# A change to a kernel

A Trainium2 kernel in Tile for eight cores. Each change is traced through the code before it is run; then its result is given, and at the end why.

## The inputs

From the reference program:

~~~python
D_MODEL = 1024
BATCH = 1
SEQ = 256
DEPTH = 2
N_MIXERS = 4
D_FF = 2816
BLOCK = 128
LN_EPS = 1e-5
RMS_EPS = 1e-6
NEG = -1e30
SWA_HEADS = 16
SWA_KV_HEADS = 4
SWA_HEAD_DIM = 64
SWA_WINDOW = 128
MLA_HEADS = 16
MLA_Q_LORA = 768
MLA_KV_LORA = 256
MLA_NOPE = 64
MLA_ROPE = 32
MLA_V = 64
ROPE_THETA = 10000.0
DSA_HEADS = 16
DSA_KV_HEADS = 4
DSA_HEAD_DIM = 64
IDX_HEADS = 8
IDX_DIM = 64
IDX_TOPK = 256
SB_HEADS = 16
SB_HEAD_DIM = 64
ALPHA = (2.0 * DEPTH) ** 0.25
BETA = (8.0 * DEPTH) ** -0.25
kernel_name = "interleaved_hybrid_swa_mla_dsa_stickbreak_macaron"
_drawn_inputs = setup_float32
def setup_float32(seed: int = 0) -> dict:
    key = jax.random.key(0)
    ks = iter(jax.random.split(key, 32))
    def dense(shape, fan_in, scale=1.0):
        return jax.random.normal(next(ks), shape, jnp.float32) * (scale * fan_in ** -0.5)
    def gain(shape):
        return 1.0 + 0.02 * jax.random.normal(next(ks), shape, jnp.float32)
    nA, nB, nC, nD = (_n_layers_of(m) for m in range(N_MIXERS))
    D = D_MODEL
    a_in = (SWA_HEADS + 2 * SWA_KV_HEADS) * SWA_HEAD_DIM
    b_in = MLA_Q_LORA + MLA_KV_LORA + MLA_ROPE
    c_in = (DSA_HEADS + 2 * DSA_KV_HEADS) * DSA_HEAD_DIM + IDX_HEADS * IDX_DIM + IDX_DIM + IDX_HEADS
    d_in = 3 * SB_HEADS * SB_HEAD_DIM
    return {
        "x": jax.random.normal(next(ks), (BATCH, SEQ, D), jnp.float32),
        "ffn1_w_gu": dense((DEPTH, D, 2 * D_FF), D),
        "ffn1_w_down": dense((DEPTH, D_FF, D), D_FF, BETA),
        "ffn2_w_gu": dense((DEPTH, D, 2 * D_FF), D),
        "ffn2_w_down": dense((DEPTH, D_FF, D), D_FF, BETA),
        "ln_g": gain((DEPTH, 3, D)),
        "ln_b": 0.02 * jax.random.normal(next(ks), (DEPTH, 3, D), jnp.float32),
        "a_w_in": dense((nA, D, a_in), D),
        "a_sinks": jax.random.normal(next(ks), (nA, SWA_HEADS), jnp.float32),
        "a_w_o": dense((nA, SWA_HEADS * SWA_HEAD_DIM, D), SWA_HEADS * SWA_HEAD_DIM, BETA),
        "b_w_in": dense((nB, D, b_in), D),
        "b_q_norm": gain((nB, MLA_Q_LORA)),
        "b_w_uq": dense((nB, MLA_Q_LORA, MLA_HEADS * (MLA_NOPE + MLA_ROPE)), MLA_Q_LORA),
        "b_kv_norm": gain((nB, MLA_KV_LORA)),
        "b_w_ukv": dense((nB, MLA_KV_LORA, MLA_HEADS * (MLA_NOPE + MLA_V)), MLA_KV_LORA),
        "b_w_o": dense((nB, MLA_HEADS * MLA_V, D), MLA_HEADS * MLA_V, BETA),
        "c_w_in": dense((nC, D, c_in), D),
        "c_w_o": dense((nC, DSA_HEADS * DSA_HEAD_DIM, D), DSA_HEADS * DSA_HEAD_DIM, BETA),
        "d_w_in": dense((nD, D, d_in), D),
        "d_w_o": dense((nD, SB_HEADS * SB_HEAD_DIM, D), SB_HEADS * SB_HEAD_DIM, BETA),
    }
def setup_float32(seed=0):
    import zlib
    import numpy as np
    out = dict(_drawn_inputs(seed))
    spreads = {}
    factors = {'a_sinks': 4.178, 'b_q_norm': 8.0, 'b_kv_norm': 8.0}
    for name, (base, spread) in spreads.items():
        noise = np.random.default_rng([zlib.crc32(name.encode()), seed]).standard_normal(out[name].shape)
        drawn = base * np.exp(spread * noise) if base else spread * noise
        out[name] = __import__('jax').numpy.asarray(drawn.astype(out[name].dtype))
    for name, factor in factors.items():
        out[name] = (out[name] * factor).astype(out[name].dtype)
    return out
def setup_inputs():
    return {k: jnp.asarray(v).astype(jnp.bfloat16) for k, v in setup_float32(0).items()}
~~~

## The kernel

This version passes the check below.

~~~python
import numpy as np
import concourse.bass as bass
from concourse import mybir
BF = mybir.dt.bfloat16
F32 = mybir.dt.float32
I32 = mybir.dt.int32
ALU = mybir.AluOpType
ACT = mybir.ActivationFunctionType
CORES = ("core_a", "core_b", "hbm")
ALPHA = (2.0 * 2) ** 0.25
LN_EPS = 1e-5
RMS_EPS = 1e-6
NEG = -1e30
FS = 352
KT = 8
def input_shard_spec():
    return {
        "ffn1_w_down": (None, CORES, None),
        "ffn2_w_down": (None, CORES, None),
        "a_sinks": (None, CORES),
        "a_w_o": (None, CORES, None),
        "b_w_uq": (None, None, CORES),
        "b_w_ukv": (None, None, CORES),
        "b_w_o": (None, CORES, None),
    }
def _tables():
    f = np.float32
    import ml_dtypes
    b16 = ml_dtypes.bfloat16
    slopes = np.array([2.0 ** (-8.0 * (i + 1) / 16) for i in range(16)], f)
    qi = np.arange(128)[:, None]
    kj = np.arange(256)[None, :]
    dist = qi + 128 - kj
    ok = (dist >= 0) & (dist < 128)
    bias = np.where(ok[None], -slopes[:, None, None] * dist[None].astype(f), f(NEG)).astype(f)
    bias = bias.reshape(8, 2, 128, 256).transpose(0, 2, 1, 3).copy()
    causal = np.where(dist >= 0, f(0), f(NEG)).astype(f)
    sel = np.zeros((8, 128, 16), f)
    for r in range(8):
        sel[r, 16 * r + np.arange(16), np.arange(16)] = 1
    mask = np.zeros((128, 2, 16), f)
    for p in range(128):
        mask[p, 0, p % 16] = 0.25
        mask[p, 1, p % 16] = 1.0
    bfc = np.concatenate([np.eye(128, dtype=f), mask.reshape(128, 32), np.zeros((128, 128), f)], 1)
    for i in range(32):
        bfc[i, 160 + 64 + i] = 1
        bfc[i, 160 + 96 + i] = 1
        bfc[32 + i, 160 + 64 + i] = 1
        bfc[32 + i, 160 + 96 + i] = 1
    pos = np.arange(256, dtype=f)
    inv = (10000.0 ** (-np.arange(0, 32, 2, dtype=f) / f(32))).astype(f)
    ang = pos[:, None] * inv[None]
    cos, sin = np.cos(ang).astype(f), np.sin(ang).astype(f)
    sc = f(96.0 ** -0.5)
    cs = np.full((128, 256), sc, f)
    cs[64:80] = cs[80:96] = cos.T * sc
    cs[96:112] = -sin.T * sc
    cs[112:128] = sin.T * sc
    kr = np.zeros((8, 32, 2, 2, 16), f)
    for r in range(8):
        for h in range(2):
            t = 128 * h + 16 * r + np.arange(16)
            kr[r, 0:16, 0, h] = kr[r, 16:32, 0, h] = cos[t].T
            kr[r, 0:16, 1, h] = -sin[t].T
            kr[r, 16:32, 1, h] = sin[t].T
    fc = np.concatenate([cs, causal], 1)
    return dict(bias=bias.reshape(8 * 128, 512), sel=sel.reshape(8 * 128, 16).astype(b16), bfc=bfc.astype(b16),
                fc=fc, kr=kr.reshape(8 * 32, 64))
def kernel(tc, ins, outs):
    nc = tc.nc
    out = outs[0]
    G = [list(range(8))]
    T = {k: nc.inline_tensor(v, name="tab_" + k) for k, v in _tables().items()}
    pid = nc.sync.partition_id()
    from contextlib import ExitStack
    with ExitStack() as es:
        wp = es.enter_context(tc.sbuf_pool(name="wts", bufs=1))
        ex = es.enter_context(tc.sbuf_pool(name="exch", bufs=1))
        wk = es.enter_context(tc.sbuf_pool(name="work", bufs=2))
        ps = es.enter_context(tc.psum_pool(name="ps", bufs=1))
        def pst(shape, tag, bufs, dt=F32):
            return ps.tile(shape, dt, tag=tag, name=tag, bufs=bufs)
        def wt(shape, name, dt=BF):
            return wp.tile(shape, dt, name=name)
        xs = wt([128, 2, 1024], "xs")
        bfc = wt([128, 288], "bfc")
        ident = bfc[:, 0:128]
        mask = [bfc[:, 128:144], bfc[:, 144:160]]
        emap = bfc[0:64, 160:288]
        selt = wt([128, 16], "selt")
        vecs = wt([104, 128], "vecs")
        gu = [wt([128, KT, 2, FS], f"gu{i}") for i in range(4)]
        dn = [wt([128, 3, 1024], f"dn{i}") for i in range(4)]
        aq = wt([128, KT, 128], "aq")
        ak = wt([128, KT, 2, 64], "ak")
        av = wt([128, KT, 64], "av")
        awo = wt([128, 1024], "awo")
        biasA = wt([128, 2, 256], "biasA", F32)
        sinkb = wt([128, 2], "sinkb")
        fc = wt([128, 512], "fc", F32)
        cs, causal = fc[:, 0:256], fc[:, 256:512]
        krt = wt([32, 2, 2, 16], "krt", F32)
        bw = wt([128, KT, 1088], "bw")
        uqs = wt([128, 6, 192], "uqs")
        ukvs = wt([128, 2, 256], "ukvs")
        bwo = wt([128, 1024], "bwo")
        gate = [None]
        def ld(o, i, eng=None):
            d = (eng or nc.sync).dma_start(out=o, in_=i)
            if gate[0] is not None:
                tc.add_manual_dep(d.ins, gate[0].ins.name, mybir.DependencyInfo(mybir.DependencyClass.Sync, mybir.DependencyReason.DATA), reason="paced load")
        def kp(ap):
            return ap.rearrange("(k p) f -> p k f", p=128)
        def gu_piece(i, c, n):
            l, src = i // 2, ins[("ffn1", "ffn2")[i % 2] + "_w_gu"]
            st = KT // n
            for g in range(2):
                ld(gu[i][:, c * st:(c + 1) * st, g, :], kp(src[l, c * st * 128:(c + 1) * st * 128, bass.ds(pid * FS + g * 8 * FS, FS)]))
        def dn_piece(i, m):
            l, src = i // 2, ins[("ffn1", "ffn2")[i % 2] + "_w_down"]
            M = 128 if m < 2 else 96
            ld(dn[i][0:M, m, :], src[l, 128 * m:128 * m + M, :])
        def L(f, *a):
            return lambda: f(*a)
        kvh = nc.sync.snap(pid // 2)
        aw = ins["a_w_in"]
        loads = {
            "aq": lambda: ld(aq[:], kp(aw[0, :, bass.ds(pid * 128, 128)])),
            "ak": lambda: ld(ak[:, :, 0, :], kp(aw[0, :, bass.ds(kvh * 64 + 1024, 64)])),
            "av": lambda: ld(av[:], kp(aw[0, :, bass.ds(kvh * 64 + 1280, 64)])),
            "awo": lambda: ld(awo[:], ins["a_w_o"][0, :, :]),
            "bias": lambda: ld(biasA[:].rearrange("p h k -> p (h k)"), T["bias"][bass.ds(pid * 128, 128), :]),
            "fc": lambda: ld(fc[:], T["fc"][:, :]),
            "krt": lambda: ld(krt[:].rearrange("p a b c -> p (a b c)"), T["kr"][bass.ds(pid * 32, 32), :]),
            "uq": lambda: ld(uqs[:], kp(ins["b_w_uq"][0, :, :])),
            "ukv": lambda: ld(ukvs[:], kp(ins["b_w_ukv"][0, :, :])),
            "bwo": lambda: ld(bwo[:], ins["b_w_o"][0, :, :]),
        }
        for k in range(KT):
            loads[f"bw{k}"] = L(lambda k: ld(bw[:, k, 0:1056], ins["b_w_in"][0, 128 * k:128 * k + 128, :]), k)
        for i in range(4):
            for c in range(4):
                loads[f"gu{i}.{c}"] = L(gu_piece, i, c, 4)
            for m in range(3):
                loads[f"dn{i}.{m}"] = L(dn_piece, i, m)
        rx2 = [[ex.tile([128, 1024], BF, name=f"rx{s}_{h}") for h in range(2)] for s in range(2)]
        rx = [rx2[s % 2] for s in range(6)]
        agA = [[ex.tile([128, 8, 8, 16], BF, name=f"ag{s}_{h}") for h in range(2)] for s in range(2)]
        agM = [ex.tile([128, 8, 11, 16], BF, name=f"agm_{h}") for h in range(2)]
        ag = [agA[0], agA[1], agA[0], agM, agA[1]]
        fin = [ex.tile([128, 1024], BF, name=f"fin{h}") for h in range(2)]
        pay = []
        for h in range(2):
            p = ex.tile([128, 11, 16], BF, name=f"pay{h}")
            nc.gpsimd.memset(p[:], 0.0)
            pay.append(p)
        onesd = wt([128, 128], "onesd")
        nc.gpsimd.memset(onesd[:], 1.0 / 1024)
        warm = wt([128, 512], "warm")
        nc.vector.memset(warm[:], 0.0)
        ones = wt([128, 128], "ones")
        nc.gpsimd.memset(ones[:], 1.0)
        alphaI = wt([128, 128], "alphaI", F32)
        alltiles = [t[:] for row in [*rx2, *agA, agM, fin] for t in row]
        cc = es.enter_context(tc.collective(replica_groups=G, shared_outs=alltiles, sems=24))
        sem_i = [0]
        def send(dst, src, **pat):
            s = cc.sems[sem_i[0]]
            sem_i[0] += 1
            inc = cc.remote_dma_broadcast_einops(dst[:], src[:], remote_sem=s, **pat)
            cc.wait_inc(s, inc, acquire=[dst[:]])
        for h in range(2):
            ld(xs[:, h, :], ins["x"][0, 128 * h:128 * h + 128, :])
        ld(bfc[:], T["bfc"][:, :], nc.scalar)
        gu_piece(0, 0, 4)
        ld(selt[:], T["sel"][bass.ds(pid * 128, 128), :])
        for c in range(1, 4):
            gu_piece(0, c, 4)
        for m in range(3):
            dn_piece(0, m)
        vT = wt([128, 104], "vT", F32)
        nsink = wt([128, 2], "nsink", F32)
        uq = wt([128, 6, 2, 128], "uq")
        uqv = uqs[:].rearrange("p k (h f) -> p k h f", h=2)
        wkn = wt([128, 2, 2, 128], "wkn")
        ukv4 = ukvs[:].rearrange("p k (h f) -> p k h f", h=2)
        def load_vecs():
            for k, lo, n in (("ln_g", 0, 48), ("ln_b", 48, 48), ("b_q_norm", 96, 6), ("b_kv_norm", 102, 2)):
                v = ins[k][:, :, :] if n == 48 else ins[k][:, :]
                ld(vecs[lo:lo + n, :], v.flatten().rearrange("(a p) -> a p", p=128))
            ld(sinkb[:], ins["a_sinks"][0:1, :].broadcast_to([128, 2]))
        def prep_vecs():
            vps = pst([128, 104], "g", 4, BF)
            nc.tensor.transpose(vps[:], vecs[:], ident[0:104, 0:104])
            nc.scalar.copy(vT[:], vps[:])
            nc.gpsimd.tensor_scalar(nsink[:], sinkb[:], -1.0, None, ALU.mult)
        def prep_swa():
            nc.gpsimd.tensor_copy(ak[:, :, 1, :], ak[:, :, 0, :])
        def prep_mla():
            nc.gpsimd.memset(wkn[:], 0.0)
            nc.gpsimd.tensor_copy(bw[:, :, 1056:1072], bw[:, :, 1040:1056])
            nc.gpsimd.tensor_copy(bw[:, :, 1072:1088], bw[:, :, 1024:1040])
            nc.gpsimd.tensor_copy(wkn[:, :, :, 0:64], ukv4[:, :, :, 0:64])
            nc.gpsimd.tensor_copy(uq[:, :, :, 96:112], uqv[:, :, :, 80:96])
            nc.gpsimd.tensor_copy(uq[:, :, :, 112:128], uqv[:, :, :, 64:80])
            nc.gpsimd.tensor_copy(uq[:, :, :, 0:96], uqv)
        res = [None, None]
        xT = [wt([128, KT, 128], f"xT{h}") for h in range(2)]
        def prologue(h):
            tp = [pst([128, 4, 128], "d", 2, BF) for _ in range(2)]
            for k in range(KT):
                nc.tensor.transpose(tp[k // 4][:, k % 4, :], xs[:, h, 128 * k:128 * k + 128], ident)
            nc.vector.tensor_copy(xT[h][:, 0:4, :], tp[0][:])
            nc.scalar.copy(xT[h][:, 4:8, :], tp[1][:])
        def own_residual(h):
            rp = pst([128, KT, 16], "y", 2)
            for k in range(KT):
                nc.tensor.matmul(rp[:, k, :], lhsT=xs[:, h, 128 * k:128 * k + 128], rhs=selt[:], start=True, stop=True)
            r = wk.tile([128, KT, 16], F32, name=f"res{h}")
            nc.scalar.copy(r[:], rp[:])
            res[h] = r
        first = [None]
        def mm(*a, **k):
            i = nc.tensor.matmul(*a, **k)
            if first[0] is None:
                first[0] = i
            return i
        def partial_out(s, h, pd):
            sb = wk.tile([128, 1024], BF, name=f"part{h}", bufs=1)
            nc.vector.tensor_copy(sb[:, 0:512], pd[0][:])
            nc.scalar.copy(sb[:, 512:1024], pd[1][:])
            residual(h)
            send(rx[s][h], sb, rearrange="R (S a) f -> S (R a) f")
        MS = [128, 128, 96]
        def act_gate(g, m):
            M = MS[m]
            th = wk.tile([128, 128], F32, name="th", bufs=3)
            nc.scalar.activation(th[0:M, :], g, ACT.Tanh, scale=0.5)
            w = wk.tile([128, 128], F32, name="w", bufs=3)
            nc.vector.scalar_tensor_tensor(w[0:M, :], th[0:M, :], 1.0, g, ALU.add, ALU.mult)
            return w
        def act_up(w, u, m):
            ht = wk.tile([128, 128], BF, name="ht", bufs=6)
            nc.vector.tensor_tensor(ht[0:MS[m], :], w[0:MS[m], :], u, ALU.mult)
            return ht
        def ffn(i, s, h, x, k_outer=False):
            hts = []
            def wgu(k, e, m):
                return gu[i][:, k, e, 128 * m:128 * m + MS[m]]
            if k_outer:
                gs = [pst([128, 2, 128], "g", 4) for _ in range(3)]
                for k in range(KT):
                    for m in range(3):
                        for e in range(2):
                            mm(gs[m][0:MS[m], e, :], lhsT=wgu(k, e, m), rhs=x(k), start=(k == 0 and e == 0), stop=(k == KT - 1 and e == 1))
                for m in range(3):
                    w = act_gate(gs[m][0:MS[m], 0, :], m)
                    hts.append(act_up(w, gs[m][0:MS[m], 1, :], m))
                yield
            else:
                for m in range(3):
                    g, u = [pst([128, 128], "g", 4) for _ in range(2)]
                    for k in range(KT):
                        mm(g[0:MS[m], :], lhsT=wgu(k, 0, m), rhs=x(k), start=(k == 0), stop=(k == KT - 1))
                    w = act_gate(g[0:MS[m], :], m)
                    for k in range(KT):
                        mm(u[0:MS[m], :], lhsT=wgu(k, 1, m), rhs=x(k), start=(k == 0), stop=(k == KT - 1))
                    hts.append(act_up(w, u[0:MS[m], :], m))
                    yield
            pd = [pst([128, 512], "d", 2) for _ in range(2)]
            for ms in ((0, 1), (2,)):
                for n in range(2):
                    for m in ms:
                        mm(pd[n][:], lhsT=hts[m][0:MS[m], :], rhs=dn[i][0:MS[m], m, 512 * n:512 * n + 512], start=(m == 0), stop=(m == 2))
            partial_out(s, h, pd)
            yield
        def rsqrt(v, n, between=()):
            between = list(between)
            def t(tag):
                return wk.tile([128, n], F32, name=f"{tag}{n}", bufs=4)
            y, a, b, d, r = [t("nr_" + c) for c in "yabdr"]
            nc.vector.tensor_scalar(y[:].bitcast(I32), v[:].bitcast(I32), -0.5, 1596981248.0, ALU.mult, ALU.add)
            if between:
                between.pop(0)()
            nc.vector.scalar_tensor_tensor(a[:], y[:], 0.668156087398529, y[:], ALU.mult, ALU.mult)
            if between:
                between.pop(0)()
            nc.vector.tensor_tensor(b[:], a[:], v[:], ALU.mult)
            nc.vector.scalar_tensor_tensor(d[:], b[:], -2.078683976856639, b[:], ALU.add, ALU.mult)
            nc.vector.scalar_tensor_tensor(r[:], d[:], 1.9424988349539405, y[:], ALU.add, ALU.mult)
            return r
        ypt = [None, None]
        def residual(h):
            ypt[h] = pst([128, 10, 16], "y", 2)[:]
            mm(ypt[h][:, 0:KT, :].rearrange("p k a -> p (k a)"), lhsT=alphaI[:], rhs=res[h][:].rearrange("p k a -> p (k a)"), start=True, stop=False, skip_group_check=True)
        def reduce_partials(s, h, mk):
            yp = ypt[h]
            for k in range(KT):
                mm(yp[:, k, :], lhsT=rx[s][h][:, 128 * k:128 * k + 128], rhs=mk, start=False, stop=(k == KT - 1), skip_group_check=True)
            yy = wk.tile([128, KT, 2, 16], BF, name="yy")
            nc.vector.tensor_copy(yy[:, :, 0, :], yp[:, 0:KT, :])
            nc.scalar.activation(yy[:, :, 1, :], yp[:, 0:KT, :], ACT.Square)
            return yp, yy
        def normalize(h, yp, yy, li):
            st = yp[:, KT:KT + 2, :]
            for k in range(KT):
                mm(st, lhsT=onesd[:], rhs=yy[:, k, :, :], start=(k == 0), stop=(k == KT - 1))
            msq = wk.tile([128, 16], F32, name="msq")
            nc.scalar.activation(msq[:], st[:, 0, :], ACT.Square)
            mu = wk.tile([128, 1, 16], F32, name="mu")
            nc.scalar.copy(mu[:, 0, :], st[:, 0, :])
            v = wk.tile([128, 16], F32, name="v")
            nc.vector.scalar_tensor_tensor(v[:], st[:, 1, :], LN_EPS, msq[:], ALU.add, ALU.subtract)
            cen = wk.tile([128, KT, 16], F32, name="cen")
            cg = wk.tile([128, KT, 16], F32, name="cg")
            gv = vT[:, 8 * li:8 * li + 8].unsqueeze(2).broadcast_to([128, KT, 16])
            bv = vT[:, 48 + 8 * li:56 + 8 * li].unsqueeze(2).broadcast_to([128, KT, 16])
            rstd = rsqrt(v, 16, (lambda: nc.vector.tensor_tensor(cen[:], yp[:, 0:KT, :], mu[:].broadcast_to([128, KT, 16]), ALU.subtract),
                                 lambda: nc.vector.tensor_tensor(cg[:], cen[:], gv, ALU.mult)))
            xn = wk.tile([128, KT, 16], F32, name="xn")
            nc.vector.tensor_tensor(xn[:], cg[:], rstd[:].unsqueeze(1).broadcast_to([128, KT, 16]), ALU.mult)
            return xn, bv
        def norm_send(s, h, mk, li):
            yp, yy = reduce_partials(s, h, mk)
            yield
            xn, bv = normalize(h, yp, yy, li)
            xb = wk.tile([128, KT, 16], BF, name="xb")
            nc.vector.tensor_tensor(xb[:], xn[:], bv, ALU.add)
            send(ag[s][h], xb, repeat="R p k a -> S p R k a")
            r = wk.tile([128, KT, 16], F32, name=f"res{h}")
            nc.gpsimd.tensor_tensor(r[:], xn[:], bv, ALU.add)
            res[h] = r
            yield
        def norm_mla(s, h, mk, li):
            yp, yy = reduce_partials(s, h, mk)
            yield
            xn, bv = normalize(h, yp, yy, li)
            r = wk.tile([128, KT, 16], F32, name=f"res{h}")
            nc.vector.tensor_tensor(r[:], xn[:], bv, ALU.add)
            res[h] = r
            xo = wk.tile([128, KT, 2, 16], BF, name="xo")
            nc.vector.tensor_copy(xo[:, :, 0, :], r[:])
            nc.vector.tensor_tensor(xo[:, :, 1, :], r[:], xo[:, :, 0, :], ALU.subtract)
            yield
            cp = pst([128, 10, 2, 16], "g", 4)
            for t in range(10):
                c0, M = (128 * t, 128) if t < 8 else (1024 + 32 * (t - 8), 32)
                for k in range(KT):
                    mm(cp[0:M, t], lhsT=bw[:, k, c0:c0 + M], rhs=xo[:, k], start=(k == 0), stop=(k == KT - 1))
            cl = wk.tile([128, 10, 16], F32, name="cl")
            nc.scalar.copy(cl[:, 0:8], cp[:, 0:8, 1, :])
            nc.scalar.copy(cl[0:32, 8:10], cp[0:32, 8:10, 1, :])
            c = wk.tile([128, 10, 16], F32, name="c")
            nc.vector.tensor_tensor(c[:, 0:8], cl[:, 0:8], cp[:, 0:8, 0, :], ALU.add)
            sq = wk.tile([128, KT, 16], BF, name="sq")
            nc.vector.tensor_tensor(sq[:], c[:, 0:8], c[:, 0:8], ALU.mult)
            cgm = wk.tile([128, KT, 16], F32, name="cgm")
            nc.gpsimd.tensor_tensor(cgm[:], c[:, 0:8], vT[:, 96:104].unsqueeze(2).broadcast_to([128, KT, 16]), ALU.mult)
            nc.vector.tensor_tensor(c[0:32, 8:10], cl[0:32, 8:10], cp[0:32, 8:10, 0, :], ALU.add)
            yield
            sp = pst([128, 2, 16], "g", 4)
            for t in range(6):
                mm(sp[:, 0, :], lhsT=ones[:], rhs=sq[:, t, :], start=(t == 0), stop=(t == 5))
            for t in range(6, 8):
                mm(sp[:, 1, :], lhsT=ones[:], rhs=sq[:, t, :], start=(t == 6), stop=(t == 7))
            hr = wk.tile([128, 32], F32, name="hr")
            nc.vector.tensor_scalar(hr[:, 0:16], sp[:, 0, :], 1.0 / 768, RMS_EPS, ALU.mult, ALU.add)
            nc.vector.tensor_scalar(hr[:, 16:32], sp[:, 1, :], 1.0 / 256, RMS_EPS, ALU.mult, ALU.add)
            kr = wk.tile([32, 3, 16], F32, name="kr")
            nc.gpsimd.tensor_tensor(kr[:, 0:2], c[0:32, 8:10], krt[:, :, h, :], ALU.mult)
            nc.gpsimd.tensor_tensor(kr[:, 2], kr[:, 0], kr[:, 1], ALU.add)
            nc.gpsimd.tensor_copy(pay[h][0:32, 10, :], kr[:, 2])
            klo = wk.tile([32, 16], F32, name="klo")
            nc.gpsimd.tensor_tensor(klo[:], kr[:, 2], pay[h][0:32, 10, :], ALU.subtract)
            nc.gpsimd.tensor_copy(pay[h][32:64, 10, :], klo[:])
            rr = rsqrt(hr, 32)
            ckf = wk.tile([128, 2, 16], F32, name="ckf")
            nc.vector.tensor_tensor(ckf[:], cgm[:, 6:8], rr[:, 16:32].unsqueeze(1).broadcast_to([128, 2, 16]), ALU.mult)
            nc.scalar.copy(pay[h][:, 6:8], ckf[:])
            nc.vector.tensor_tensor(pay[h][:, 0:6], cgm[:, 0:6], rr[:, 0:16].unsqueeze(1).broadcast_to([128, 6, 16]), ALU.mult)
            nc.vector.tensor_tensor(pay[h][:, 8:10], ckf[:], pay[h][:, 6:8], ALU.subtract)
            send(ag[s][h], pay[h], repeat="R p k a -> S p R k a")
            yield
        def softmax_pv(h, S, bias, init, V, wo, s, sink):
            nk = h + 1
            P = wk.tile([128, 2, 256], BF, name="P")
            for hd in range(2):
                sb = wk.tile([128, 256], F32, name="sb", bufs=4)
                nm = wk.tile([128, 1], F32, name="nm", bufs=4)
                nc.vector.tensor_tensor_reduce(sb[:, 0:128 * nk], S[hd][:, 0:128 * nk], bias(hd), -1.0, init(hd), ALU.add, ALU.min, nm[:])
                sm = wk.tile([128, 1], F32, name="sm", bufs=4)
                pu = wk.tile([128, 256], BF, name="pu", bufs=4)
                nc.scalar.activation(pu[:, 0:128 * nk], sb[:, 0:128 * nk], ACT.Exp, bias=nm[:], scale=-1.0, accum_out=sm[:])
                if sink:
                    se = wk.tile([128, 1], F32, name="se", bufs=4)
                    nc.scalar.activation(se[:], nsink[:, hd:hd + 1], ACT.Exp, bias=nm[:], scale=-1.0)
                    nc.vector.tensor_tensor(sm[:], sm[:], se[:], ALU.add)
                rc = wk.tile([128, 1], F32, name="rc", bufs=4)
                nc.vector.reciprocal(rc[:], sm[:])
                nc.vector.tensor_scalar(P[:, hd, 0:128 * nk], pu[:, 0:128 * nk], rc[:], None, ALU.mult)
            yield
            pt = [pst([128, nk, 128], "g", 4, BF) for _ in range(2)]
            pts = wk.tile([128, 2, 2, 128], BF, name="pts")
            for hd in range(2):
                for kb in range(nk):
                    nc.tensor.transpose(pt[hd][:, kb, :], P[:, hd, 128 * kb:128 * kb + 128], ident)
            nc.vector.tensor_copy(pts[:, 0, 0:nk, :], pt[0][:])
            nc.scalar.copy(pts[:, 1, 0:nk, :], pt[1][:])
            yield
            op = pst([128, 128], "g", 4)
            for hd in range(2):
                for kb in range(nk):
                    mm(op[64 * hd:64 * hd + 64, :], lhsT=V(kb, hd), rhs=pts[:, hd, kb, :], start=(kb == 0), stop=(kb == nk - 1))
            oT = wk.tile([128, 128], BF, name="oT")
            nc.scalar.copy(oT[:], op[:])
            yield
            pd = [pst([128, 512], "d", 2) for _ in range(2)]
            for n in range(2):
                mm(pd[n][:], lhsT=oT[:], rhs=wo[:, 512 * n:512 * n + 512], start=True, stop=True)
            partial_out(s, h, pd)
            yield
        kTa = wt([128, 256], "kTa")
        Va = wt([128, 2, 64], "Va")
        def swa(s, h, x):
            qk = pst([128, 2, 128], "g", 4)
            for e, w in ((0, aq), (1, ak)):
                for k in range(KT):
                    lw = w[:, k, :] if e == 0 else w[:, k, :, :].rearrange("p d f -> p (d f)")
                    mm(qk[:, e, :], lhsT=lw, rhs=x(k), start=(k == 0), stop=(k == KT - 1))
            qT = wk.tile([128, 128], BF, name="qT")
            nc.scalar.mul(qT[:], qk[:, 0, :], 0.125)
            nc.vector.tensor_copy(kTa[:, 128 * h:128 * h + 128], qk[:, 1, :])
            vtp = pst([64, 128], "g", 4)
            for k in range(KT):
                mm(vtp[:], lhsT=av[:, k, :], rhs=x(k), start=(k == 0), stop=(k == KT - 1))
            vts = wk.tile([64, 128], BF, name="vts")
            nc.scalar.copy(vts[:], vtp[:])
            yield
            nk = h + 1
            S = []
            for hd in range(2):
                sp = pst([128, 256], "g", 4)
                mm(sp[:, 0:128 * nk], lhsT=qT[64 * hd:64 * hd + 64, :], rhs=kTa[64 * hd:64 * hd + 64, 0:128 * nk], start=True, stop=True)
                S.append(sp)
            vp = pst([128, 64], "g", 4, BF)
            nc.tensor.transpose(vp[:], vts[:], ident[0:64, 0:64])
            nc.scalar.copy(Va[:, h, :], vp[:])
            off = 128 * (1 - h)
            yield from softmax_pv(h, S, lambda hd: biasA[:, hd, off:256], lambda hd: nsink[:, hd:hd + 1], lambda kb, hd: Va[:, kb, :], awo, s, True)
        kTb = wt([128, 2, 256], "kTb", F32)
        Vb = wt([128, 2, 128], "Vb")
        def mla(s, h):
            e = ag[s - 1][h]
            kp_ = pst([128, 2, 128], "g", 4)
            for hd in range(2):
                for t in range(4):
                    mm(kp_[:, hd, :], lhsT=wkn[:, t % 2, hd, :], rhs=e[:, :, 6 + t, :], start=(t == 0), stop=False)
                mm(kp_[:, hd, :], lhsT=emap, rhs=e[0:64, :, 10, :], start=False, stop=True)
            nc.scalar.copy(kTb[:, :, 128 * h:128 * h + 128], kp_[:])
            ckv = wk.tile([128, 2, 8, 16], BF, name="ckv")
            for t in range(2):
                nc.vector.tensor_copy(ckv[:, t], e[:, :, 6 + t, :])
            qp = pst([128, 2, 128], "g", 4)
            for hd in range(2):
                for t in range(6):
                    mm(qp[:, hd, :], lhsT=uq[:, t, hd, :], rhs=e[:, :, t, :], start=(t == 0), stop=(t == 5))
            qT = wk.tile([128, 2, 128], F32, name="qTb")
            nc.vector.tensor_tensor(qT[:], qp[:], cs[:, 128 * h:128 * h + 128].unsqueeze(1).broadcast_to([128, 2, 128]), ALU.mult)
            vp = pst([128, 128], "g", 4)
            for t in range(2):
                mm(vp[:], lhsT=ckv[:, t].rearrange("p r a -> p (r a)"), rhs=ukv4[:, t, :, 64:128], start=(t == 0), stop=(t == 1))
            nc.scalar.copy(Vb[:, h, :], vp[:])
            yield
            nk = h + 1
            S = []
            for hd in range(2):
                sp = pst([128, 256], "g", 4)
                mm(sp[:, 0:128 * nk], lhsT=qT[:, hd, :], rhs=kTb[:, hd, 0:128 * nk], start=True, stop=True)
                S.append(sp)
            off = 128 * (1 - h)
            yield from softmax_pv(h, S, lambda hd: causal[:, off:256], lambda hd: 3.0e38, lambda kb, hd: Vb[:, kb, 64 * hd:64 * hd + 64], bwo, s, False)
        def norm_out(s, h, mk, li):
            yp, yy = reduce_partials(s, h, mk)
            yield
            xn, bv = normalize(h, yp, yy, li)
            xb = wk.tile([128, KT, 16], BF, name="xb")
            nc.vector.tensor_tensor(xb[:], xn[:], bv, ALU.add)
            yield
            fp = pst([16, 1024], "g", 4, BF)
            for k in range(KT):
                nc.tensor.transpose(fp[:, 128 * k:128 * k + 128], xb[:, k, :], ident)
            fo = wk.tile([16, 1024], BF, name="fo")
            nc.vector.tensor_copy(fo[:, 0:512], fp[:, 0:512])
            nc.scalar.copy(fo[:, 512:1024], fp[:, 512:1024])
            send(fin[h], fo, repeat="R a f -> S (R a) f")
            nc.sync.dma_start(out=out[0, 128 * h:128 * h + 128, :], in_=fin[h][:])
            yield
        def program(h):
            x = [lambda k: xT[h][:, k, :]] + [(lambda k, s=s: ag[s][h][:, :, k, :]) for s in range(5)]
            yield from ffn(0, 0, h, x[0], k_outer=(h == 0))
            yield from norm_send(0, h, mask[0], 0)
            yield from swa(1, h, x[1])
            yield from norm_send(1, h, mask[1], 1)
            yield from ffn(1, 2, h, x[2])
            yield from norm_send(2, h, mask[0], 2)
            yield from ffn(2, 3, h, x[3])
            yield from norm_mla(3, h, mask[0], 3)
            yield from mla(4, h)
            yield from norm_send(4, h, mask[1], 4)
            yield from ffn(3, 5, h, x[5])
            yield from norm_out(5, h, mask[0], 5)
        plan = """
        A:GU0 prep_vecs B:F0 A:D
        B:F1 B:F2 A:R aq ak av prep_swa A:S
        B:D awo bias
        A:Q gu1.0 gu1.1
        B:R gu1.2 gu1.3
        A:SC B:S dn1.0
        A:PT A:PV A:WO
        B:Q dn1.1 dn1.2 gu2.0
        A:R gu2.1 gu2.2
        B:SC A:S gu2.3
        B:PT B:PV B:WO
        A:F0 B:R dn2.0 dn2.1 dn2.2
        A:F1 B:S A:F2 A:D
        B:F0 A:R bw0 bw1 bw2 bw3
        B:F1 A:S B:F2 B:D
        A:F0 B:R bw4 bw5 bw6 bw7
        A:F1 B:S A:F2 A:D
        B:F0 A:R uq ukv fc krt prep_mla
        B:F1 A:S B:F2 A:C B:D A:C2 bwo
        A:KQ gu3.0 gu3.1
        B:R A:SC B:S A:PT A:PV A:WO B:C gu3.2 gu3.3
        B:C2 A:R dn3.0 dn3.1 dn3.2
        A:S B:KQ B:SC A:F0 B:PT B:PV B:WO A:F1 A:F2
        B:R A:D B:S
        B:F0 A:R B:F1 A:S B:F2 A:O B:D B:R B:S B:O
        """
        progs = {"A": program(0), "B": program(1)}
        preps = {"prep_vecs": prep_vecs, "prep_swa": prep_swa, "prep_mla": prep_mla}
        ET = mybir.EngineType
        with tc.manual_schedule(engines={ET.PE, ET.SP}):
            wu = pst([128, 512], "g", 4)
            for _ in range(14):
                nc.tensor.matmul(wu[:], lhsT=onesd[:], rhs=warm[:], start=True, stop=True)
            prologue(0)
            prologue(1)
            own_residual(0)
            own_residual(1)
            load_vecs()
            nc.vector.tensor_scalar(alphaI[:], ident, ALPHA, None, ALU.mult)
            for w in plan.split():
                if ":" in w:
                    first[0] = None
                    next(progs[w[0]])
                    if first[0] is not None:
                        gate[0] = first[0]
                elif w in preps:
                    preps[w]()
                else:
                    loads[w]()
            for p in progs.values():
                assert next(p, "end") == "end"
~~~

## The check

Each version is built for the chip and then run in the instruction-level simulator with its race detector on. The run must end, and the outputs must be finite and agree with the reference within bounds. A version can fail by a data race, a semaphore race, a deadlock, NaN or inf, wrong values, a read of memory that it has not written, or a refusal by the build. The simulator fills memory that was never written with NaN and refuses most reads of bytes that still belong to an earlier tile. Tile gives a tile its slot at its first write; tiles of one tag take their slots in the order in which the code first writes them, while other ready work may be reordered; a deadlock over slots is found when the kernel is built.

## Change 1, to the kernel above

~~~diff
--- before.py
+++ after.py
@@ -161,7 +161,7 @@
         nc.vector.memset(warm[:], 0.0)
         ones = wt([128, 128], "ones")
         nc.gpsimd.memset(ones[:], 1.0)
-        alphaI = wt([128, 128], "alphaI", F32)
+        bva = wt([128, 48], "bva", F32)
         alltiles = [t[:] for row in [*rx2, *agA, agM, fin] for t in row]
         cc = es.enter_context(tc.collective(replica_groups=G, shared_outs=alltiles, sems=24))
         sem_i = [0]
@@ -194,6 +194,7 @@
             vps = pst([128, 104], "g", 4, BF)
             nc.tensor.transpose(vps[:], vecs[:], ident[0:104, 0:104])
             nc.scalar.copy(vT[:], vps[:])
+            nc.gpsimd.tensor_scalar(bva[:], vT[:, 48:96], ALPHA, None, ALU.mult)
             nc.gpsimd.tensor_scalar(nsink[:], sinkb[:], -1.0, None, ALU.mult)
         def prep_swa():
             nc.gpsimd.tensor_copy(ak[:, :, 1, :], ak[:, :, 0, :])
@@ -217,8 +218,9 @@
             rp = pst([128, KT, 16], "y", 2)
             for k in range(KT):
                 nc.tensor.matmul(rp[:, k, :], lhsT=xs[:, h, 128 * k:128 * k + 128], rhs=selt[:], start=True, stop=True)
-            r = wk.tile([128, KT, 16], F32, name=f"res{h}")
-            nc.scalar.copy(r[:], rp[:])
+            r = wk.tile([128, 2, KT, 16], BF, name=f"res{h}")
+            nc.scalar.mul(r[:, 0], rp[:], ALPHA)
+            nc.vector.scalar_tensor_tensor(r[:, 1], rp[:], ALPHA, r[:, 0], ALU.mult, ALU.subtract)
             res[h] = r
         first = [None]
         def mm(*a, **k):
@@ -230,7 +232,6 @@
             sb = wk.tile([128, 1024], BF, name=f"part{h}", bufs=1)
             nc.vector.tensor_copy(sb[:, 0:512], pd[0][:])
             nc.scalar.copy(sb[:, 512:1024], pd[1][:])
-            residual(h)
             send(rx[s][h], sb, rearrange="R (S a) f -> S (R a) f")
         MS = [128, 128, 96]
         def act_gate(g, m):
@@ -254,18 +255,22 @@
                     for m in range(3):
                         for e in range(2):
                             mm(gs[m][0:MS[m], e, :], lhsT=wgu(k, e, m), rhs=x(k), start=(k == 0 and e == 0), stop=(k == KT - 1 and e == 1))
+                yield
+                ws = [act_gate(gs[m][0:MS[m], 0, :], m) for m in range(3)]
                 for m in range(3):
-                    w = act_gate(gs[m][0:MS[m], 0, :], m)
-                    hts.append(act_up(w, gs[m][0:MS[m], 1, :], m))
+                    hts.append(act_up(ws[m], gs[m][0:MS[m], 1, :], m))
                 yield
             else:
                 for m in range(3):
                     g, u = [pst([128, 128], "g", 4) for _ in range(2)]
                     for k in range(KT):
                         mm(g[0:MS[m], :], lhsT=wgu(k, 0, m), rhs=x(k), start=(k == 0), stop=(k == KT - 1))
-                    w = act_gate(g[0:MS[m], :], m)
                     for k in range(KT):
                         mm(u[0:MS[m], :], lhsT=wgu(k, 1, m), rhs=x(k), start=(k == 0), stop=(k == KT - 1))
+                    yield
+                    w = act_gate(g[0:MS[m], :], m)
+                    if m == 2:
+                        yield
                     hts.append(act_up(w, u[0:MS[m], :], m))
                     yield
             pd = [pst([128, 512], "d", 2) for _ in range(2)]
@@ -273,39 +278,37 @@
                 for n in range(2):
                     for m in ms:
                         mm(pd[n][:], lhsT=hts[m][0:MS[m], :], rhs=dn[i][0:MS[m], m, 512 * n:512 * n + 512], start=(m == 0), stop=(m == 2))
+            yield
             partial_out(s, h, pd)
             yield
-        def rsqrt(v, n, between=()):
-            between = list(between)
-            def t(tag):
-                return wk.tile([128, n], F32, name=f"{tag}{n}", bufs=4)
-            y, a, b, d, r = [t("nr_" + c) for c in "yabdr"]
+        def rsqrt_tiles(n):
+            return [wk.tile([128, n], F32, name=f"nr_{c}{n}", bufs=4) for c in "yabdr"]
+        def rsqrt_head(v, y, a):
             nc.vector.tensor_scalar(y[:].bitcast(I32), v[:].bitcast(I32), -0.5, 1596981248.0, ALU.mult, ALU.add)
-            if between:
-                between.pop(0)()
             nc.vector.scalar_tensor_tensor(a[:], y[:], 0.668156087398529, y[:], ALU.mult, ALU.mult)
-            if between:
-                between.pop(0)()
-            nc.vector.tensor_tensor(b[:], a[:], v[:], ALU.mult)
+        def rsqrt_tail(y, b, d, r):
             nc.vector.scalar_tensor_tensor(d[:], b[:], -2.078683976856639, b[:], ALU.add, ALU.mult)
             nc.vector.scalar_tensor_tensor(r[:], d[:], 1.9424988349539405, y[:], ALU.add, ALU.mult)
-            return r
         ypt = [None, None]
         def residual(h):
             ypt[h] = pst([128, 10, 16], "y", 2)[:]
-            mm(ypt[h][:, 0:KT, :].rearrange("p k a -> p (k a)"), lhsT=alphaI[:], rhs=res[h][:].rearrange("p k a -> p (k a)"), start=True, stop=False, skip_group_check=True)
+            for e in range(2):
+                mm(ypt[h][:, 0:KT, :].rearrange("p k a -> p (k a)"), lhsT=ident, rhs=res[h][:, e].rearrange("p k a -> p (k a)"), start=(e == 0), stop=False, skip_group_check=True)
         def reduce_partials(s, h, mk):
+            residual(h)
             yp = ypt[h]
             for k in range(KT):
                 mm(yp[:, k, :], lhsT=rx[s][h][:, 128 * k:128 * k + 128], rhs=mk, start=False, stop=(k == KT - 1), skip_group_check=True)
+            return yp
+        def normalize(yp, li):
             yy = wk.tile([128, KT, 2, 16], BF, name="yy")
             nc.vector.tensor_copy(yy[:, :, 0, :], yp[:, 0:KT, :])
             nc.scalar.activation(yy[:, :, 1, :], yp[:, 0:KT, :], ACT.Square)
-            return yp, yy
-        def normalize(h, yp, yy, li):
+            yield
             st = yp[:, KT:KT + 2, :]
             for k in range(KT):
                 mm(st, lhsT=onesd[:], rhs=yy[:, k, :, :], start=(k == 0), stop=(k == KT - 1))
+            yield
             msq = wk.tile([128, 16], F32, name="msq")
             nc.scalar.activation(msq[:], st[:, 0, :], ACT.Square)
             mu = wk.tile([128, 1, 16], F32, name="mu")
@@ -316,29 +319,44 @@
             cg = wk.tile([128, KT, 16], F32, name="cg")
             gv = vT[:, 8 * li:8 * li + 8].unsqueeze(2).broadcast_to([128, KT, 16])
             bv = vT[:, 48 + 8 * li:56 + 8 * li].unsqueeze(2).broadcast_to([128, KT, 16])
-            rstd = rsqrt(v, 16, (lambda: nc.vector.tensor_tensor(cen[:], yp[:, 0:KT, :], mu[:].broadcast_to([128, KT, 16]), ALU.subtract),
-                                 lambda: nc.vector.tensor_tensor(cg[:], cen[:], gv, ALU.mult)))
+            y, a, b, d, r = rsqrt_tiles(16)
+            rsqrt_head(v, y, a)
+            nc.vector.tensor_tensor(cen[:], yp[:, 0:KT, :], mu[:].broadcast_to([128, KT, 16]), ALU.subtract)
+            nc.vector.tensor_tensor(b[:], a[:], v[:], ALU.mult)
+            nc.vector.tensor_tensor(cg[:], cen[:], gv, ALU.mult)
+            yield
+            rsqrt_tail(y, b, d, r)
+            yield
             xn = wk.tile([128, KT, 16], F32, name="xn")
-            nc.vector.tensor_tensor(xn[:], cg[:], rstd[:].unsqueeze(1).broadcast_to([128, KT, 16]), ALU.mult)
+            nc.vector.tensor_tensor(xn[:], cg[:], r[:].unsqueeze(1).broadcast_to([128, KT, 16]), ALU.mult)
             return xn, bv
+        def split_res(h, ra):
+            r = wk.tile([128, 2, KT, 16], BF, name=f"res{h}")
+            nc.gpsimd.tensor_copy(r[:, 0], ra[:])
+            nc.gpsimd.tensor_tensor(r[:, 1], ra[:], r[:, 0], ALU.subtract)
+            res[h] = r
         def norm_send(s, h, mk, li):
-            yp, yy = reduce_partials(s, h, mk)
-            yield
-            xn, bv = normalize(h, yp, yy, li)
+            yp = reduce_partials(s, h, mk)
+            yield
+            xn, bv = yield from normalize(yp, li)
             xb = wk.tile([128, KT, 16], BF, name="xb")
             nc.vector.tensor_tensor(xb[:], xn[:], bv, ALU.add)
             send(ag[s][h], xb, repeat="R p k a -> S p R k a")
-            r = wk.tile([128, KT, 16], F32, name=f"res{h}")
-            nc.gpsimd.tensor_tensor(r[:], xn[:], bv, ALU.add)
-            res[h] = r
+            xa = wk.tile([128, KT, 16], F32, name="xa")
+            nc.gpsimd.tensor_scalar(xa[:], xn[:], ALPHA, None, ALU.mult)
+            ra = wk.tile([128, KT, 16], F32, name="ra")
+            nc.gpsimd.tensor_tensor(ra[:], xa[:], bva[:, 8 * li:8 * li + 8].unsqueeze(2).broadcast_to([128, KT, 16]), ALU.add)
+            split_res(h, ra)
             yield
         def norm_mla(s, h, mk, li):
-            yp, yy = reduce_partials(s, h, mk)
-            yield
-            xn, bv = normalize(h, yp, yy, li)
-            r = wk.tile([128, KT, 16], F32, name=f"res{h}")
+            yp = reduce_partials(s, h, mk)
+            yield
+            xn, bv = yield from normalize(yp, li)
+            r = wk.tile([128, KT, 16], F32, name="rf")
             nc.vector.tensor_tensor(r[:], xn[:], bv, ALU.add)
-            res[h] = r
+            ra = wk.tile([128, KT, 16], F32, name="ra")
+            nc.gpsimd.tensor_scalar(ra[:], r[:], ALPHA, None, ALU.mult)
+            split_res(h, ra)
             xo = wk.tile([128, KT, 2, 16], BF, name="xo")
             nc.vector.tensor_copy(xo[:, :, 0, :], r[:])
             nc.vector.tensor_tensor(xo[:, :, 1, :], r[:], xo[:, :, 0, :], ALU.subtract)
@@ -348,6 +366,7 @@
                 c0, M = (128 * t, 128) if t < 8 else (1024 + 32 * (t - 8), 32)
                 for k in range(KT):
                     mm(cp[0:M, t], lhsT=bw[:, k, c0:c0 + M], rhs=xo[:, k], start=(k == 0), stop=(k == KT - 1))
+            yield
             cl = wk.tile([128, 10, 16], F32, name="cl")
             nc.scalar.copy(cl[:, 0:8], cp[:, 0:8, 1, :])
             nc.scalar.copy(cl[0:32, 8:10], cp[0:32, 8:10, 1, :])
@@ -364,6 +383,7 @@
                 mm(sp[:, 0, :], lhsT=ones[:], rhs=sq[:, t, :], start=(t == 0), stop=(t == 5))
             for t in range(6, 8):
                 mm(sp[:, 1, :], lhsT=ones[:], rhs=sq[:, t, :], start=(t == 6), stop=(t == 7))
+            yield
             hr = wk.tile([128, 32], F32, name="hr")
             nc.vector.tensor_scalar(hr[:, 0:16], sp[:, 0, :], 1.0 / 768, RMS_EPS, ALU.mult, ALU.add)
             nc.vector.tensor_scalar(hr[:, 16:32], sp[:, 1, :], 1.0 / 256, RMS_EPS, ALU.mult, ALU.add)
@@ -374,7 +394,10 @@
             klo = wk.tile([32, 16], F32, name="klo")
             nc.gpsimd.tensor_tensor(klo[:], kr[:, 2], pay[h][0:32, 10, :], ALU.subtract)
             nc.gpsimd.tensor_copy(pay[h][32:64, 10, :], klo[:])
-            rr = rsqrt(hr, 32)
+            y, a, b, d, rr = rsqrt_tiles(32)
+            rsqrt_head(hr, y, a)
+            nc.vector.tensor_tensor(b[:], a[:], hr[:], ALU.mult)
+            rsqrt_tail(y, b, d, rr)
             ckf = wk.tile([128, 2, 16], F32, name="ckf")
             nc.vector.tensor_tensor(ckf[:], cgm[:, 6:8], rr[:, 16:32].unsqueeze(1).broadcast_to([128, 2, 16]), ALU.mult)
             nc.scalar.copy(pay[h][:, 6:8], ckf[:])
@@ -405,6 +428,7 @@
             for hd in range(2):
                 for kb in range(nk):
                     nc.tensor.transpose(pt[hd][:, kb, :], P[:, hd, 128 * kb:128 * kb + 128], ident)
+            yield
             nc.vector.tensor_copy(pts[:, 0, 0:nk, :], pt[0][:])
             nc.scalar.copy(pts[:, 1, 0:nk, :], pt[1][:])
             yield
@@ -412,12 +436,14 @@
             for hd in range(2):
                 for kb in range(nk):
                     mm(op[64 * hd:64 * hd + 64, :], lhsT=V(kb, hd), rhs=pts[:, hd, kb, :], start=(kb == 0), stop=(kb == nk - 1))
+            yield
             oT = wk.tile([128, 128], BF, name="oT")
             nc.scalar.copy(oT[:], op[:])
             yield
             pd = [pst([128, 512], "d", 2) for _ in range(2)]
             for n in range(2):
                 mm(pd[n][:], lhsT=oT[:], rhs=wo[:, 512 * n:512 * n + 512], start=True, stop=True)
+            yield
             partial_out(s, h, pd)
             yield
         kTa = wt([128, 256], "kTa")
@@ -428,12 +454,13 @@
                 for k in range(KT):
                     lw = w[:, k, :] if e == 0 else w[:, k, :, :].rearrange("p d f -> p (d f)")
                     mm(qk[:, e, :], lhsT=lw, rhs=x(k), start=(k == 0), stop=(k == KT - 1))
+            vtp = pst([64, 128], "g", 4)
+            for k in range(KT):
+                mm(vtp[:], lhsT=av[:, k, :], rhs=x(k), start=(k == 0), stop=(k == KT - 1))
+            yield
             qT = wk.tile([128, 128], BF, name="qT")
             nc.scalar.mul(qT[:], qk[:, 0, :], 0.125)
             nc.vector.tensor_copy(kTa[:, 128 * h:128 * h + 128], qk[:, 1, :])
-            vtp = pst([64, 128], "g", 4)
-            for k in range(KT):
-                mm(vtp[:], lhsT=av[:, k, :], rhs=x(k), start=(k == 0), stop=(k == KT - 1))
             vts = wk.tile([64, 128], BF, name="vts")
             nc.scalar.copy(vts[:], vtp[:])
             yield
@@ -445,6 +472,7 @@
                 S.append(sp)
             vp = pst([128, 64], "g", 4, BF)
             nc.tensor.transpose(vp[:], vts[:], ident[0:64, 0:64])
+            yield
             nc.scalar.copy(Va[:, h, :], vp[:])
             off = 128 * (1 - h)
             yield from softmax_pv(h, S, lambda hd: biasA[:, hd, off:256], lambda hd: nsink[:, hd:hd + 1], lambda kb, hd: Va[:, kb, :], awo, s, True)
@@ -460,7 +488,7 @@
             nc.scalar.copy(kTb[:, :, 128 * h:128 * h + 128], kp_[:])
             ckv = wk.tile([128, 2, 8, 16], BF, name="ckv")
             for t in range(2):
-                nc.vector.tensor_copy(ckv[:, t], e[:, :, 6 + t, :])
+                nc.gpsimd.tensor_copy(ckv[:, t], e[:, :, 6 + t, :])
             qp = pst([128, 2, 128], "g", 4)
             for hd in range(2):
                 for t in range(6):
@@ -478,18 +506,20 @@
                 sp = pst([128, 256], "g", 4)
                 mm(sp[:, 0:128 * nk], lhsT=qT[:, hd, :], rhs=kTb[:, hd, 0:128 * nk], start=True, stop=True)
                 S.append(sp)
+            yield
             off = 128 * (1 - h)
             yield from softmax_pv(h, S, lambda hd: causal[:, off:256], lambda hd: 3.0e38, lambda kb, hd: Vb[:, kb, 64 * hd:64 * hd + 64], bwo, s, False)
         def norm_out(s, h, mk, li):
-            yp, yy = reduce_partials(s, h, mk)
-            yield
-            xn, bv = normalize(h, yp, yy, li)
+            yp = reduce_partials(s, h, mk)
+            yield
+            xn, bv = yield from normalize(yp, li)
             xb = wk.tile([128, KT, 16], BF, name="xb")
             nc.vector.tensor_tensor(xb[:], xn[:], bv, ALU.add)
             yield
             fp = pst([16, 1024], "g", 4, BF)
             for k in range(KT):
                 nc.tensor.transpose(fp[:, 128 * k:128 * k + 128], xb[:, k, :], ident)
+            yield
             fo = wk.tile([16, 1024], BF, name="fo")
             nc.vector.tensor_copy(fo[:, 0:512], fp[:, 0:512])
             nc.scalar.copy(fo[:, 512:1024], fp[:, 512:1024])
@@ -511,36 +541,34 @@
             yield from ffn(3, 5, h, x[5])
             yield from norm_out(5, h, mask[0], 5)
         plan = """
-        A:GU0 prep_vecs B:F0 A:D
-        B:F1 B:F2 A:R aq ak av prep_swa A:S
-        B:D awo bias
-        A:Q gu1.0 gu1.1
-        B:R gu1.2 gu1.3
-        A:SC B:S dn1.0
-        A:PT A:PV A:WO
-        B:Q dn1.1 dn1.2 gu2.0
-        A:R gu2.1 gu2.2
-        B:SC A:S gu2.3
-        B:PT B:PV B:WO
-        A:F0 B:R dn2.0 dn2.1 dn2.2
-        A:F1 B:S A:F2 A:D
-        B:F0 A:R bw0 bw1 bw2 bw3
-        B:F1 A:S B:F2 B:D
-        A:F0 B:R bw4 bw5 bw6 bw7
-        A:F1 B:S A:F2 A:D
-        B:F0 A:R uq ukv fc krt prep_mla
-        B:F1 A:S B:F2 A:C B:D A:C2 bwo
+        A:GU prep_vecs A:a B:F0 B:a0 A:D B:F1 B:a1 A:P B:F2 B:w2 B:h2
+        A:R A:y aq ak av prep_swa B:D A:S A:L1 A:L2 A:L3 awo bias B:P
+        A:Q gu1.0 gu1.1 A:q
+        B:R B:y gu1.2 gu1.3
+        A:SC B:S B:L1 A:SM B:L2 B:L3 dn1.0
+        A:PT A:pc A:PV A:oc A:WO A:P
+        B:Q B:q dn1.1 dn1.2 gu2.0
+        A:R A:y gu2.1 gu2.2
+        B:SC A:S A:L1 B:SM A:L2 A:L3 gu2.3
+        B:PT B:pc B:PV B:oc B:WO B:P
+        A:F0 A:a0 B:R B:y A:F1 dn2.0 B:S A:a1 B:L1 A:F2 A:w2 B:L2 A:h2 B:L3 A:D A:P
+        dn2.1 dn2.2
+        B:F0 B:a0 A:R A:y B:F1 bw0 bw1 A:S B:a1 A:L1 B:F2 B:w2 A:L2 B:h2 A:L3 B:D B:P
+        bw2 bw3
+        A:F0 A:a0 B:R B:y A:F1 bw4 bw5 B:S A:a1 B:L1 A:F2 A:w2 B:L2 A:h2 B:L3 A:D A:P
+        bw6 bw7
+        B:F0 B:a0 A:R A:y B:F1 uq ukv A:S B:a1 A:L1 B:F2 B:w2 A:L2 B:h2 A:L3 prep_mla B:D fc krt A:C A:c B:P A:C2 A:c2 bwo
         A:KQ gu3.0 gu3.1
-        B:R A:SC B:S A:PT A:PV A:WO B:C gu3.2 gu3.3
-        B:C2 A:R dn3.0 dn3.1 dn3.2
-        A:S B:KQ B:SC A:F0 B:PT B:PV B:WO A:F1 A:F2
-        B:R A:D B:S
-        B:F0 A:R B:F1 A:S B:F2 A:O B:D B:R B:S B:O
+        B:R B:y A:SC B:S A:SM B:L1 B:L2 B:L3 A:PT A:pc A:PV A:oc A:WO A:P B:C B:c gu3.2 gu3.3
+        B:C2 B:c2 A:R A:y dn3.0 dn3.1 dn3.2
+        A:S A:L1 A:L2 A:L3 B:KQ B:SC B:SM A:F0 A:a0 B:PT B:pc B:PV B:oc B:WO B:P A:F1 A:a1 A:F2 A:w2 A:h2
+        A:D B:R B:y A:P B:S B:L1 B:L2 B:L3
+        B:F0 B:a0 A:R A:y B:F1 A:S B:a1 A:L1 B:F2 B:w2 A:L2 B:h2 A:L3 B:D B:P A:O A:o B:R B:y B:S B:L1 B:L2 B:L3 B:O B:o
         """
         progs = {"A": program(0), "B": program(1)}
         preps = {"prep_vecs": prep_vecs, "prep_swa": prep_swa, "prep_mla": prep_mla}
         ET = mybir.EngineType
-        with tc.manual_schedule(engines={ET.PE, ET.SP}):
+        with tc.manual_schedule(engines={ET.PE, ET.SP, ET.DVE, ET.Activation, ET.Pool}):
             wu = pst([128, 512], "g", 4)
             for _ in range(14):
                 nc.tensor.matmul(wu[:], lhsT=onesd[:], rhs=warm[:], start=True, stop=True)
@@ -549,7 +577,6 @@
             own_residual(0)
             own_residual(1)
             load_vecs()
-            nc.vector.tensor_scalar(alphaI[:], ident, ALPHA, None, ALU.mult)
             for w in plan.split():
                 if ":" in w:
                     first[0] = None
~~~

### Trace

1. The hunks, in order.
   - `alphaI` (F32, 512 B) gives way to `bva` (F32, 192 B). `prep_vecs` gains a Pool write of `bva`.
   - `own_residual` writes `res{h}` as [128, 2, 8, 16] BF (a high and a low part) from ACT and DVE.
   - `partial_out` drops `residual(h)`. `ffn` gets extra yields.
   - `rsqrt` is split into `rsqrt_tiles`, `rsqrt_head` and `rsqrt_tail`.
   - `residual` becomes two bf16 matmuls with `ident`, called from `reduce_partials`.
   - `normalize` becomes a generator. `split_res` and the tags `xa`, `ra`, `rf` are new.
   - `norm_mla`, `softmax_pv`, `swa`, `mla` and `norm_out` get yields. `vtp` moves up, and the `ckv` copies go to Pool.
   - The plan is rewritten. `manual_schedule` now also covers DVE, Activation and Pool. The `alphaI` write goes.

2. `bva`: who writes it before the read? `nc.gpsimd.tensor_scalar(bva[:], vT[:, 48:96], ALPHA, ...)` follows `nc.scalar.copy(vT[:], vps[:])`, which fills all 104 columns. `vecs` rows 0–103 are all loaded (48 + 48 + 6 + 2). The first read is in A:L3, after `prep_vecs` in line 1. With li 0 to 4 the slice `8 * li:8 * li + 8` stays under 48. Both operands are SBUF, so Pool may use them. No use of `alphaI` survives, since its matmul and its writer both go.

3. `own_residual`: `nc.scalar.mul(r[:, 0], rp[:], ALPHA)` writes the bf16 high part. `scalar_tensor_tensor(r[:, 1], rp[:], ALPHA, r[:, 0], mult, subtract)` then writes ALPHA·x − high. Shapes are all [128, 8, 16]. The DVE instruction has one PSUM input and one SBUF input; the Trainium skill's PSUM page allows at most one tensor input from PSUM. Both outputs lie in SBUF, so the 4-byte PSUM write rule does not apply.

4. `residual`: does the sum still come out as ALPHA·res? `start=(e == 0)` clears the bank's bits and overwrites 128 columns. e=1 finds the bits set and adds the low part. The eight `yp[:, k, :]` matmuls have `start=False` and add as well. The identity is exact in bf16, and high plus low keeps about 16 bits, far finer than the bf16 partial sums beside it.
   Later `mm(st, ..., start=(k == 0))` clears the bits of the same bank. The PSUM page says only bits are cleared, not data, and nothing adds to `yp` afterwards, so `cen` reads intact sums.

5. Value algebra. `norm_send`: `xa` = ALPHA·xn and `ra` = xa + ALPHA·b, which is ALPHA·(xn + b). `norm_mla`: `ra` = ALPHA·r. `split_res` gives bf16(ra) and ra − bf16(ra). ALPHA is applied exactly once in each path. In `normalize`, b = a·v comes after `cen` and before `rsqrt_tail`, and `cg` follows `cen`. The formula is unchanged, as is the width-32 call in `norm_mla`.

6. Do the plan words match the yields? Counting gives:
   - outer ffn: GU a D P
   - other ffn: F0 a0 F1 a1 F2 w2 h2 D P
   - `norm_send`: R y S L1 L2 L3
   - `swa`: Q q SC SM PT pc PV oc WO P
   - `norm_mla`: the six, then C c C2 c2
   - `mla`: KQ SC SM PT pc PV oc WO P
   - `norm_out`: the six, then O o

   Walking A: GU a D P, six, ten of swa, six, nine, six, nine, ten of `norm_mla`, nine of mla, six, nine, eight. B gives the same with nine at the start. Every word falls in sequence and nothing remains, so the closing `assert` holds.

7. With five engines in written order, can a slot wait point forward in the text? Tag "y", 2 slots: rp0, rp1, then A:R and B:R strictly alternate to the end. Each new R needs the tile two back, whose last read (`cen` in L1) is earlier. For example, the second A:R (after `B:Q B:q`) needs the first A:L1 of line 2.

8. Tag "d", 2 slots: each D or WO takes both and P frees both. Line 1 has A:D … A:P, and B:D comes in line 2 after it. `B:D A:S … B:P` is followed by A:WO only later. `B:D fc krt A:C A:c B:P` has no D or WO between. `A:D B:R B:y A:P` is followed by B:F0, with B:D later. No pair overlaps.

9. Tag "g", 4 slots, numbered by first write.
   - wu=1, GU=2–4, vps=5 (needs 1, never read afterwards). A:a reads 2–4. B:F0=6,7 and B:F1=8,9 together need the slots of 2–5, all read already; B:F2=10,11 needs 6,7, read in B:a0.
   - A:Q=12,13 needs 8,9. A:SC=14,15,16 needs 10, 11 and qk 12, read in A:q. A:PT=17,18 needs 13 and score tile 14, read in A:SM. A:PV=19 needs another tile of A:SC, read in A:SM too.
   - B:Q=20,21 needs the last tile of A:SC (A:SM) and 17 (A:pc). B:SC=22–24 needs 18, 19 (A:oc) and 20 (B:q).
   - B:PT=25,26 needs 21,22; B:PV=27 needs another tile of B:SC, read in B:SM. A:F0=28,29 needs the last tile of B:SC (B:SM) and 25.

10. The tight late part of "g". A:C needs B:F1's gate (B:a1 earlier), and A:C2 needs that block's up tile. A:KQ takes 3: B:F2's two (B:h2 earlier) and cp (A:c). A:SC needs the C2 tile (A:c2) and `kp_` (copied inside KQ). B:C and B:C2 need the second A score tile and the first `pt`. B:KQ needs the other `pt`, op (A:oc) and B's cp (B:c).
   A:F0 sits between B:SM and B:PT. It takes B:KQ's qp and vp slots, already read. B:PT then needs the two B score tiles (B:SM). B:PV needs A:F0's gate, and A:a0 precedes it. A:F2 needs `pt` and op (B:oc). A:O needs B:F1's gate. Every wait points backward.

11. SBUF tags. `yy`, `cen`, `cg`, `xn`, `v`, `mu` live from y to L3, and consecutive norms do not overlap, so two buffers suffice. `w` has 3 buffers for the three `ws` of the outer ffn, and `act_up` frees them before B:a0. `ht` has 6: three for A plus one for B before A:D, then two more. `xo` goes L3 to C, `cgm` c to c2, `ckv` stays inside KQ. All readers precede the next writers in text.

12. Space: growth is `xa`, `ra`, `rf` at 2 × 512 B each (3072 B), less 320 B. The tiles add up to about 197600 B per partition against about 208 KiB (212992 B). The margin is about 15 KB.

13. `vtp` before the `qk` copies, and `ckv` on Pool: `vts` still follows the `av` matmuls. `ckv` reads `e`, SBUF bytes acquired by the c2 send, and Tile tracks the Pool write to the `vp` matmul. `agM` is written only once per half, so no later remote write meets the slower Pool read.

14. Sends: 6 rx, 5 ag and 1 fin per half make 24, equal to `sems=24`, each with its own semaphore. Is a shared buffer rewritten early? rx[s+2] at a core comes from a peer that has received ag[s] from all, and ag[s] depends through `yp` on the reads of rx[s]. ag[2] over ag[0] follows rx[1] partials, which depend on the Q matmuls. Moving `residual` removes no such edge. The engine that issues `wait_inc` is not printed; all cores run one text, so a wait needs only sends at the same or earlier text.

15. Pool in order: `prep_mla` comes after the `bw`, `uq` and `ukv` loads, whose gates are earlier matmuls. `krt` is loaded after it and before A:c2. A gate taken at R is now the residual matmul, which only opens loads earlier, into buffers written once. `prep_swa` follows `ak`.

16. Weighing: no fault was found. The riskiest change is putting DVE, Activation and Pool in written order over four "g" slots, with A:F0 between B:SM and B:PT. It closes: `B:SM` has read the two B score tiles before B:PT, and `A:a0` and `B:pc` have freed slots before B:PV. The unprinted send internals remain the residual doubt. A pass is forecast.

Verdict before the run: it passes the check (chance of passing: 87 in 100).

### Result

The version passed the check.

## Why change 1 passed

A near version read memory that it had not written, or went out of bounds:

~~~text
concourse.bass_interp.WorkerFailure: Worker process crashed during simulation: 1 (exit code 1), 2 (exit code 1), 3 (exit code 1), 4 (exit code 1), 5 (exit code 1), 6 (exit code 1), 7 (exit code 1), 8 (exit code 1)
Worker 1 raised RuntimeError: Attempt to read data for sbuf tensor krt_127 (id: 25) accessed memory that's uninitialized
(The other workers' errors are in this exception's `raised`, and on stderr.)
~~~

From that version to this one:

~~~diff
--- before.py
+++ after.py
@@ -558,5 +558,5 @@
         A:F0 A:a0 B:R B:y A:F1 bw4 bw5 B:S A:a1 B:L1 A:F2 A:w2 B:L2 A:h2 B:L3 A:D A:P
         bw6 bw7
-        B:F0 B:a0 A:R A:y B:F1 uq ukv A:S B:a1 A:L1 B:F2 B:w2 A:L2 B:h2 A:L3 prep_mla B:D A:C A:c B:P A:C2 A:c2 fc krt bwo
+        B:F0 B:a0 A:R A:y B:F1 uq ukv A:S B:a1 A:L1 B:F2 B:w2 A:L2 B:h2 A:L3 prep_mla B:D fc krt A:C A:c B:P A:C2 A:c2 bwo
         A:KQ gu3.0 gu3.1
         B:R B:y A:SC B:S A:SM B:L1 B:L2 B:L3 A:PT A:pc A:PV A:oc A:WO A:P B:C B:c gu3.2 gu3.3
~~~

The version holds only if every load word precedes, in the plan, the word whose segment reads that buffer. The easiest place to break it is `norm_mla`, which now gives ten words. The segment run by `A:c2` holds `nc.gpsimd.tensor_tensor(kr[:, 0:2], c[0:32, 8:10], krt[:, :, h, :], ALU.mult)`. `loads["krt"]` is the only writer of `krt`, so it must be traced before that segment. The passing line reads `prep_mla B:D fc krt A:C A:c B:P A:C2 A:c2 bwo`. The load stands four words of the A and B programs ahead of the read, and Tile makes the Pool multiply wait for it.

The near version had `A:C A:c B:P A:C2 A:c2 fc krt bwo`. There the read came first in program order, so the later load could only be ordered behind it. The message says the same: `sbuf tensor krt_127` "accessed memory that's uninitialized". The message names no instruction; that multiply at `A:c2` is the likely reader, the only earlier reader in the text. `fc` moved too, but its first readers are in `mla`, `cs` at `A:KQ` and `causal` at `A:SM`, after the load in both versions.

The deciding rule comes from the code and from Tile's tracking of accesses in program order; the message confirms it.

On a chip. No chip run of this version is shown, and a pass in the simulator leaves that open.

The trace in hindsight. The forecast was right. Step 15 decided the point that the near run tests: "`krt` is loaded after it and before A:c2". It took one short sentence, while step 16 ranked the four "g" slots as riskiest. Recounted, steps 6 to 10 agree with the plan, the 24 sends of step 14 agree with `sems=24`, and the growth of 3072 B less 320 B in step 12 holds. 

Step 14 left a point open: "The engine that issues `wait_inc` is not printed". By default the call executes nothing and holds no engine; later accesses to the acquired buffers wait. The pass settles in the simulator the doubt about the unprinted send internals.

To carry over. When a generator kernel is cut into finer plan words and its loads are placed among them, find for each loaded buffer the segment that first reads it, and check that the load word comes before that word.
